# A change to a kernel

A Trainium2 kernel in Tile for eight cores. Each change is traced through the code before it is run; then its result is given, and at the end why.

## The inputs

From the reference program:

~~~python
D_MODEL = 2048
BATCH = 1
SEQ = 256
DEPTH = 2
GRID_W = 64
CTX_LEN = 256
N_MLA_HEADS = 8
Q_RANK = 512
KV_RANK = 256
QK_NOPE = 128
QK_ROPE = 64
V_HEAD = 128
QK_HEAD = QK_NOPE + QK_ROPE
ATTN_SCALE = QK_HEAD ** -0.5
MLA_IN = Q_RANK + KV_RANK + QK_ROPE
MLA_OUT = N_MLA_HEADS * V_HEAD
Q_BLOCK = 128
ROPE_AXIS = QK_ROPE // 2
ROPE_FREQS = ROPE_AXIS // 2
ROPE_THETA = 10000.0
POOL_WIDTH = D_MODEL // 2
POOL_WINDOWS = (2, 4, 8, 16)
POOL_GROUPS = len(POOL_WINDOWS)
POOL_GROUP = POOL_WIDTH // POOL_GROUPS
IN_WIDTH = MLA_IN + POOL_WIDTH
EVEN_MIX_WIDTH = MLA_OUT + POOL_WIDTH
FOURIER_GROUPS = 4
FOURIER_GROUP = D_MODEL // FOURIER_GROUPS
D_FF = 4 * D_MODEL
EPS = 1e-6
N_EVEN = (DEPTH + 1) // 2
N_ODD = DEPTH // 2
kernel_name = 'hybrid_mla_pool_fourier_dit'
_drawn_inputs = setup_float32
def setup_float32(seed: int = 0) -> dict:
    key = jax.random.key(0)
    ks = jax.random.split(key, 20)
    def nrm(k, shape, scale):
        return jax.random.normal(k, shape, jnp.float32) * scale
    return {
        'x': nrm(ks[0], (BATCH, SEQ, D_MODEL), 1.0),
        'c': nrm(ks[1], (BATCH, D_MODEL), 1.0),
        'ctx': nrm(ks[2], (BATCH, CTX_LEN, D_MODEL), 1.0),
        'c_ctx': nrm(ks[3], (D_MODEL,), 1.0),
        'w_mod': nrm(ks[4], (DEPTH, D_MODEL, 6 * D_MODEL), 0.5 * D_MODEL ** -0.5),
        'b_mod': nrm(ks[5], (DEPTH, 6 * D_MODEL), 0.02),
        'norm1': 1.0 + nrm(ks[6], (DEPTH, D_MODEL), 0.05),
        'norm2': 1.0 + nrm(ks[7], (DEPTH, D_MODEL), 0.05),
        'w_in': nrm(ks[8], (N_EVEN, D_MODEL, IN_WIDTH), D_MODEL ** -0.5),
        'q_norm': 1.0 + nrm(ks[9], (N_EVEN, Q_RANK), 0.05),
        'w_uq': nrm(ks[10], (N_EVEN, Q_RANK, N_MLA_HEADS * QK_HEAD), Q_RANK ** -0.5),
        'kv_norm': 1.0 + nrm(ks[11], (N_EVEN, KV_RANK), 0.05),
        'w_ukv': nrm(ks[12], (N_EVEN, KV_RANK, N_MLA_HEADS * (QK_NOPE + V_HEAD)), KV_RANK ** -0.5),
        'w_pool': nrm(ks[13], (N_EVEN, POOL_GROUPS, POOL_GROUP, POOL_GROUP), POOL_GROUP ** -0.5),
        'pool_scale': 1.0 + nrm(ks[14], (N_EVEN, POOL_WIDTH), 0.1),
        'w_out_even': nrm(ks[15], (N_EVEN, EVEN_MIX_WIDTH, D_MODEL), EVEN_MIX_WIDTH ** -0.5),
        'w_out_odd': nrm(ks[16], (N_ODD, D_MODEL, D_MODEL), D_MODEL ** -0.5),
        'w_mlp1': nrm(ks[17], (DEPTH, D_MODEL, D_FF), D_MODEL ** -0.5),
        'w_mlp2': nrm(ks[18], (DEPTH, D_FF, D_MODEL), D_FF ** -0.5),
        'final_norm': 1.0 + nrm(ks[19], (D_MODEL,), 0.05),
    }
def setup_float32(seed=0):
    import zlib
    import numpy as np
    out = dict(_drawn_inputs(seed))
    spreads = {}
    factors = {'ctx': 5.174,
     'norm1': 3.855,
     'q_norm': 8.0,
     'w_uq': 2.997,
     'kv_norm': 8.0,
     'pool_scale': 2.755,
     'norm2': 4.68}
    for name, (base, spread) in spreads.items():
        noise = np.random.default_rng([zlib.crc32(name.encode()), seed]).standard_normal(out[name].shape)
        drawn = base * np.exp(spread * noise) if base else spread * noise
        out[name] = __import__('jax').numpy.asarray(drawn.astype(out[name].dtype))
    for name, factor in factors.items():
        out[name] = (out[name] * factor).astype(out[name].dtype)
    return out
def setup_inputs():
    return {k: jnp.asarray(v).astype(jnp.bfloat16) for k, v in setup_float32(0).items()}
~~~

## The kernel

This version passes the check below. Lines that stand in the diff are not repeated here, as marked.

~~~python
import numpy as np
import concourse.bass as bass
import concourse.tile as tile
from concourse import mybir
BF = mybir.dt.bfloat16
F16 = mybir.dt.float16
U16 = mybir.dt.uint16
F32 = mybir.dt.float32
A = mybir.AluOpType
AF = mybir.ActivationFunctionType
AX = mybir.AxisListType
ALL8 = ("core_a", "core_b", "hbm")
GROUPS = [list(range(8))]
EPS = 1e-6
SCALE = 192.0 ** -0.5
def input_shard_spec():
    return {
        "w_mlp1": (None, None, ALL8),
        "w_mlp2": (None, None, ALL8),
        "w_out_even": (None, None, ALL8),
        "w_out_odd": (None, None, ALL8),
        "w_uq": (None, None, ALL8),
        "w_ukv": (None, None, ALL8),
        "w_pool": (None, ("core_a", "core_b"), None, "hbm"),
        "pool_scale": (None, ALL8),
        "norm1": (None, ALL8),
        "norm2": (None, ALL8),
        "final_norm": (ALL8,),
    }
def _tables():
    n = np.arange(256)
    row, col = n // 64, n % 64
    inv = 10000.0 ** (-2.0 * np.arange(16) / 32)
    ang = np.stack([row[:, None] * inv, col[:, None] * inv], 1)
    ang = np.broadcast_to(ang[:, :, None, :], (256, 2, 2, 16)).reshape(256, 64)
    cosT, sinT = np.cos(ang).T, np.sin(ang).T
    cs_q = np.concatenate([cosT, sinT], 0)
    cs_k = np.concatenate([cosT, sinT], 1)
    ab = np.zeros((64, 256))
    for m in range(64):
        ab[m, m] = ab[m, 64 + m] = 1.0
        a, h, f = m // 32, (m // 16) % 2, m % 16
        if h == 0:
            src, s = a * 32 + 16 + f, -1.0
        else:
            src, s = a * 32 + f, 1.0
        ab[src, 128 + m] = ab[src, 192 + m] = s
    mt = np.zeros((8, 256, 256))
    for r in range(8):
        w = (2, 4, 8, 16)[r // 2]
        for t in range(256):
            lo, hi = max(0, t - w // 2), min(256, t + w // 2)
            mt[r, lo:hi, t] += 1.0 / (hi - lo)
# ... lines 54 to 60 stand in the diff
def kernel(tc, ins, outs):
    nc = tc.nc
    out = outs[0]
    mm, act, vec = nc.tensor.matmul, nc.scalar.activation, nc.vector
    cs_q, cs_k, ab, mt, dft, dfs = _tables()
    f16 = lambda v, nm: nc.inline_tensor(np.ascontiguousarray(v).astype(np.float16), name=nm)
    d_csq, d_csk, d_ab = f16(cs_q, "t_csq"), f16(cs_k, "t_csk"), f16(ab, "t_ab")
    d_mt, d_dft, d_dfs = f16(mt, "t_mt"), f16(dft, "t_dft"), f16(dfs, "t_dfs")
    d_id16 = f16(np.eye(128), "t_id16")
    d_id32 = nc.inline_tensor(np.eye(128, dtype=np.float32), name="t_id32")
    pid = nc.sync.partition_id()
    ld = nc.sync.dma_start
    lds = nc.scalar.dma_start
    def gather(dst, src, pat="R p c -> S p R c"):
        with tc.collective(replica_groups=GROUPS, shared_outs=[dst], sems=1) as cc:
            (r,) = cc.sems
# ... lines 77 to 82 stand in the diff
    ):
        P_mm = lambda shape=(128, 512), dt=F32: psp.tile(list(shape), dt, name="mm", tag="mm", bufs=4)
        P_acc = lambda shape=(128, 512), dt=F32: psp.tile(list(shape), dt, name="acc", tag="acc", bufs=2)
        P_tp = lambda shape=(128, 512), dt=F32: psp.tile(list(shape), dt, name="tp", tag="tp", bufs=2)
        id32 = pp.tile([128, 128], F32, name="id32")
        id16 = pp.tile([128, 128], F16, name="id16")
        idb = pp.tile([128, 128], BF, name="idb")
        ones32 = pp.tile([128, 128], F32, name="ones32")
        ones16 = pp.tile([128, 128], F16, name="ones16")
        onesb = pp.tile([128, 8], BF, name="onesb")
        epst = pp.tile([128, 1], F32, name="epst")
        vec.memset(ones32[:], 1.0)
        vec.memset(ones16[:], 1.0)
        vec.memset(onesb[:], 1.0)
        vec.memset(epst[:], EPS)
        CC = pp.tile([128, 2, 16], BF, name="CC")
        lds(out=CC[:, 0, :], in_=ins["c"][0, :].rearrange("(p k) -> p k", p=128))
        lds(out=CC[:, 1, :], in_=ins["c_ctx"][:].rearrange("(p k) -> p k", p=128))
        lds(out=id16[:], in_=d_id16[:, :])
        lds(out=id32[:], in_=d_id32[:, :])
        vec.tensor_copy(idb[:], id32[:])
        SC = pp.tile([128, 16, 2], F16, name="SC")
        for s in range(2):
            act(SC[:, :, s], CC[:, s, :], AF.Silu)
        VR = pp.tile([128, 128], BF, name="VR")
        vec.memset(VR[:], 0.0)
        V = pp.tile([128, 48], F32, name="V")
# ... lines 110 to 119 stand in the diff
            for b in range(2):
                ld(out=VR[l * 12 + b * 6:l * 12 + b * 6 + 6, :],
                   in_=bsrc[:, bass.ds(pid, 1), b, :].rearrange("j r p -> j (r p)"))
        lds(out=VR[24:28, :], in_=ins["norm1"].rearrange("l (b p) -> (l b) p", b=2))
        lds(out=VR[28:32, :], in_=ins["norm2"].rearrange("l (b p) -> (l b) p", b=2))
        lds(out=VR[32:34, :], in_=ins["final_norm"].rearrange("(b p) -> b p", b=2))
        lds(out=VR[34:35, :], in_=ins["pool_scale"][:, :])
        lds(out=VR[35:39, :], in_=ins["q_norm"].rearrange("o (b p) -> (o b) p", b=4))
        lds(out=VR[39:41, :], in_=ins["kv_norm"].rearrange("o (b p) -> (o b) p", b=2))
        vps = P_tp((128, 128), BF)
        nc.tensor.transpose(vps[:], VR[:], idb[:])
        vec.tensor_copy(V[:], vps[:, 0:48])
# ... lines 132 to 159 stand in the diff
            ld(out=WL[:, q * 8:q * 8 + 8, :], in_=wi[:, q * 8:q * 8 + 8, bass.ds(pid * 128, 128)])
        WP = s1.tile([128, 16, 256], BF, name="WP")
        for q in range(4):
            ld(out=WP[:, q * 4:q * 4 + 4, :], in_=wi[:, q * 4:q * 4 + 4, bass.ds((pid // 2) * 256 + 832, 256)])
        WUQ = s1.tile([128, 4, 192], BF, name="WUQ")
        ld(out=WUQ[:], in_=ins["w_uq"][0].rearrange("(c p) n -> p c n", p=128))
        WUK = s1.tile([128, 2, 256], BF, name="WUK")
        ld(out=WUK[:], in_=ins["w_ukv"][0].rearrange("(c p) n -> p c n", p=128))
        WPO = s1.tile([128, 2, 128], BF, name="WPO")
        ld(out=WPO[:], in_=ins["w_pool"][0, 0].rearrange("(c p) n -> p c n", p=128))
        MT = s1.tile([128, 2, 256], F16, name="MT")
        ld(out=MT[:], in_=d_mt[bass.ds(pid, 1), :, :].rearrange("r (c p) t -> p (r c) t", p=128))
        CSQ = s1.tile([128, 256], F16, name="CSQ")
        ld(out=CSQ[:], in_=d_csq[:, :])
        CSK = s1.tile([64, 512], F16, name="CSK")
        ld(out=CSK[:], in_=d_csk[:, :])
        AB = s1.tile([64, 256], F16, name="AB")
        ld(out=AB[:], in_=d_ab[:, :])
        XO = s1.tile([128, 2, 256], BF, name="XO")
        ld(out=XO[:], in_=ins["x"][0].rearrange("(t p) n -> p t n", p=128)[:, :, bass.ds(pid * 256, 256)])
# ... lines 180 to 194 stand in the diff
                    kk = hh * 8 + k
                    nc.tensor.transpose(tp[:, k, :], xn[:, kk * 128:(kk + 1) * 128], id16[:])
                dst = HT[:, hh * 8:hh * 8 + 8, i * 128:(i + 1) * 128]
                if hh == 0:
                    vec.tensor_copy(dst, tp[:])
                else:
                    nc.scalar.copy(dst, tp[:])
        x0T = pp.tile([128, 2, 256], F32, name="x0T")
        tpo = P_tp((128, 2, 256), BF)
        for b in range(2):
            for t in range(2):
                nc.tensor.transpose(tpo[:, b, t * 128:(t + 1) * 128], XO[:, t, b * 128:(b + 1) * 128], idb[:])
        vec.tensor_copy(x0T[:], tpo[:])
        psL = P_acc()
        for k in range(16):
            R, b = k // 2, k % 2
            for s in range(2):
                hsl = HT[:, k, s * 256:(s + 1) * 256]
                a_, sh_ = R1[:, R, s * 4 + b:s * 4 + b + 1], R1[:, R, s * 4 + 2 + b:s * 4 + 3 + b]
                if k % 4 == 3:
                    act(hsl, hsl, AF.Identity, scale=a_, bias=sh_)
                else:
                    vec.tensor_scalar(hsl, hsl, a_, sh_, A.mult, A.add)
            mm(psL[:], lhsT=WL[:, k, :], rhs=HT[:, k, :], start=k == 0, stop=k == 15)
# ... lines 219 to 226 stand in the diff
            wv = WQ[:, c, 128:192].rearrange("p (a h f) -> p a h f", a=2, h=2)
            wr = WQ[:, c, 192:256].rearrange("p (a h f) -> p a h f", a=2, h=2)
            vec.tensor_scalar(wr[:, :, 0, :], wv[:, :, 1, :], -1.0, None, A.mult)
            vec.tensor_copy(wr[:, :, 1, :], wv[:, :, 0, :])
        WK = s1.tile([128, 2, 256], F16, name="WK")
        for c in range(2):
            vec.tensor_scalar(WK[:, c, :], WUK[:, c, :], V[:, 39 + c:40 + c], None, A.mult)
        pl = s1.tile([128, 2, 256], F16, name="pl")
        for t in range(2):
            ps = P_mm((128, 256))
            for k in range(16):
                mm(ps[:], lhsT=HT[:, k, t * 128:(t + 1) * 128], rhs=WP[:, k, :], start=k == 0, stop=k == 15)
            vec.tensor_copy(pl[:, t, :], ps[:])
        pld = s1.tile([128, 2, 256], F16, name="pld")
        for b in range(2):
            ps = P_mm((128, 256))
            for t in range(2):
                mm(ps[:], lhsT=pl[:, t, b * 128:(b + 1) * 128], rhs=MT[:, t, :], start=t == 0, stop=t == 1)
            vec.tensor_copy(pld[:, b, :], ps[:])
        pyS = s1.tile([128, 256], F16, name="pyS")
        ps = P_mm((128, 256))
# ... lines 248 to 255 stand in the diff
        nrm = P_tp((128, 6))
        for kb in range(4):
            for c in range(2):
                mm(nrm[:, kb:kb + 1], lhsT=sqk[:, c, kb * 128:(kb + 1) * 128], rhs=onesb[:, 0:1], start=c == 0, stop=c == 1)
        for qb in range(2):
            for c in range(4):
                mm(nrm[:, 4 + qb:5 + qb], lhsT=sqL[:, c, qb * 128:(qb + 1) * 128], rhs=onesb[:, 0:1], start=c == 0, stop=c == 3)
        rr = s1.tile([128, 6], F32, name="rr")
        act(rr[:, 0:4], nrm[:, 0:4], AF.Sqrt, scale=1.0 / 256, bias=epst[:])
        act(rr[:, 4:6], nrm[:, 4:6], AF.Sqrt, scale=1.0 / 512, bias=epst[:])
        vec.reciprocal(rr[:], rr[:])
        qsc = s1.tile([128, 2], F32, name="qsc")
        vec.tensor_scalar(qsc[:], rr[:, 4:6], SCALE, None, A.mult)
        dg = s1.tile([128, 4, 128], F16, name="dg")
        rkb = P_mm()
        for kb in range(4):
            vec.tensor_scalar(dg[:, kb, :], id16[:], rr[:, kb:kb + 1], None, A.mult)
            mm(rkb[:, kb * 128:(kb + 1) * 128], lhsT=ones16[:], rhs=dg[:, kb, :], start=True, stop=True)
        rkS = s1.tile([128, 512], F32, name="rkS")
        nc.scalar.copy(rkS[:], rkb[:])
        t12 = s1.tile([64, 2, 256], F16, name="t12")
        for h in range(2):
            vec.tensor_tensor(t12[:, h, :], latR[0:64, 6, 0:256], CSK[:, h * 256:(h + 1) * 256], A.mult)
        psk = P_mm()
        mm(psk[:, 0:256], lhsT=AB[:, 0:128], rhs=t12[:, 0, :], start=True, stop=False)
        mm(psk[:, 0:256], lhsT=AB[:, 128:256], rhs=t12[:, 1, :], start=False, stop=True)
        mm(psk[:, 256:512], lhsT=AB[:, 0:128], rhs=latR[0:64, 6, 256:512], start=True, stop=True)
        krD = s1.tile([128, 512], F16, name="krD")
        nc.scalar.copy(krD[:], psk[:])
        qnT = s1.tile([128, 2, 256], F16, name="qnT")
        for h in range(2):
            ps = P_mm((128, 256))
            for c in range(4):
                mm(ps[:], lhsT=WQ[:, c, h * 128:(h + 1) * 128], rhs=latR[:, c, 0:256], start=c == 0, stop=c == 3)
            if h == 0:
                vec.tensor_copy(qnT[:, 0, :], ps[:])
            else:
                vec.tensor_tensor(qnT[:, 1, :], ps[:], CSQ[:], A.mult)
        ps = P_mm()
        for c in range(2):
            mm(ps[:], lhsT=WK[:, c, 0:128], rhs=latR[:, 4 + c, :], start=c == 0, stop=c == 1)
        knT = s1.tile([128, 512], F16, name="knT")
        vec.tensor_tensor(knT[:], ps[:], rkS[:], A.mult)
        psv = P_mm((128, 4, 128))
        for kb in range(4):
            for c in range(2):
                mm(psv[:, kb, :], lhsT=latR[:, 4 + c, kb * 128:(kb + 1) * 128], rhs=WK[:, c, 128:256], start=c == 0, stop=c == 1)
        VV = s1.tile([128, 4, 128], F16, name="VV")
        for kb in range(4):
            act(VV[:, kb, :], psv[:, kb, :], AF.Copy, scale=rr[:, kb:kb + 1])
        PT = s1.tile([128, 4, 256], F16, name="PT")
        for qb in range(2):
            pss = P_mm()
            mm(pss[:], lhsT=qnT[:, 0, qb * 128:(qb + 1) * 128], rhs=knT[:], start=True, stop=False)
            mm(pss[:], lhsT=qnT[:, 1, qb * 128:(qb + 1) * 128], rhs=krD[:], start=False, stop=True)
            mx = s1.tile([128, 1], F32, name="mx", tag="mx", bufs=2)
            vec.reduce_max(mx[:], pss[:], axis=AX.X)
            nb = s1.tile([128, 1], F32, name="nb", tag="nb", bufs=2)
            vec.tensor_scalar(nb[:], mx[:], qsc[:, qb:qb + 1], -1.0, A.mult, A.mult)
            pr = s1.tile([128, 512], F16, name="pr", tag="pr", bufs=2)
            sm = s1.tile([128, 1], F32, name="sm", tag="sm", bufs=2)
            act(pr[:], pss[:], AF.Exp, scale=qsc[:, qb:qb + 1], bias=nb[:], accum_out=sm[:])
            vec.reciprocal(sm[:], sm[:])
            vec.tensor_scalar(pr[:], pr[:], sm[:], None, A.mult)
            tp = P_tp((128, 4, 128), F16)
            for kb in range(4):
                nc.tensor.transpose(tp[:, kb, :], pr[:, kb * 128:(kb + 1) * 128], id16[:])
            vec.tensor_copy(PT[:, :, qb * 128:(qb + 1) * 128], tp[:])
        pso = P_mm((128, 256))
        for kb in range(4):
# ... lines 326 to 343 stand in the diff
            for k in range(8):
                mm(ps[:], lhsT=WO[:, 8 + k, b * 128:(b + 1) * 128], rhs=pyR[:, k, :], start=k == 0, stop=False)
            for k in range(8):
                mm(ps[:], lhsT=WO[:, k, b * 128:(b + 1) * 128], rhs=atR[:, k, :], start=False, stop=k == 7)
            vec.scalar_tensor_tensor(x1T[:, b, :], ps[:], MD0[:, 0, b:b + 1], x0T[:, b, :], A.mult, A.add)
# ... lines 349 to 371 stand in the diff
            return st, r
        def bcast(v, nm, rows=None):
            d = s2.tile([128, 2, 128], F32, name="bd", tag="bd", bufs=2)
            ps = P_tp((128, 2, 128))
            for t in range(2):
                vec.tensor_scalar(d[:, t, :], id32[:], v[:, t:t + 1], None, A.mult)
                mm(ps[:, t, :], lhsT=ones32[:], rhs=d[:, t, :], start=True, stop=True)
# ... lines 379 to 513 stand in the diff
        fnb = bcast(V[:, 32:34], "fnb")
        x3R = pp.tile([128, 2, 256], F32, name="x3R")
        tp = P_tp((128, 2, 256))
        for t in range(2):
            for b in range(2):
                nc.tensor.transpose(tp[:, t, b * 128:(b + 1) * 128], x3T[:, b, t * 128:(t + 1) * 128], id32[:])
        nc.scalar.copy(x3R[:], tp[:])
        psY = [P_acc((128, 256)) for _ in range(2)]
        for p in range(4):
            for R in range(8):
                for jj in range(2):
                    for t in range(2):
# ... lines 526 to 532 stand in the diff
        for t in range(2):
            vec.scalar_tensor_tensor(x4[:, t, :], psY[t][:], r3sq[:, t:t + 1], g2b[:], A.mult, A.mult)
# ... lines 535 to 546 stand in the diff
        s2cm.__exit__(None, None, None)
~~~

## The check

Each version is built for the chip and then run in the instruction-level simulator with its race detector on. The run must end, and the outputs must be finite and agree with the reference within bounds. A version can fail by a data race, a semaphore race, a deadlock, NaN or inf, wrong values, a read of memory that it has not written, or a refusal by the build. The simulator fills memory that was never written with NaN and refuses most reads of bytes that still belong to an earlier tile. Tile gives a tile its slot at its first write; tiles of one tag take their slots in the order in which the code first writes them, while other ready work may be reordered; a deadlock over slots is found when the kernel is built. The race detector takes semaphore waits and drains, with what follows from them, as order. Queue order serves between TensorE's matmuls and transposes, except in the row-tile case below; on another engine it does not order a compute instruction's write after an earlier compute instruction's read, whatever the distance. It also counts as data races, when nothing orders them, two engines on one PSUM bank and 32-partition quadrant, reads included; two matmuls from different row tiles of one tiling mode into one bank and quadrant; and two Pool instructions in which different Q7 cores both read or both write the same 16 partitions, the cores being counted from each operand's start partition. A wait on an engine's compute instruction covers its earlier compute instructions. Most reads of SBUF or PSUM bytes last written under another tensor's name are refused, padding included.

## Change 1, to the kernel above

~~~diff
--- before.py
+++ after.py
@@ -54,7 +54,8 @@
             mt[r, t, t] -= 1.0
     k = np.arange(512)
     th = 2 * np.pi * (np.outer(k, k) % 512) / 512
-    dft = np.stack([np.cos(th), np.sin(th)], 0) / np.sqrt(512.0)
+    dft = np.stack([np.cos(th), np.sin(th)], 1) / np.sqrt(512.0)
+    dft = dft.reshape(512, 2, 2, 256).transpose(2, 0, 1, 3).reshape(2, 512, 512)
     tn = 2 * np.pi * (np.outer(n, n) % 256) / 256
     dfs = np.stack([np.cos(tn), -np.sin(tn)], 0) / 16.0
     return cs_q, cs_k, ab, mt, dft, dfs
@@ -77,6 +78,7 @@
             inc = cc.remote_dma_broadcast_einops(dst, src, remote_sem=r, repeat=pat)
             cc.wait_inc(r, inc, acquire=[dst])
     with (
+        tc.manual_schedule(engines={mybir.EngineType.SP}),
         tc.sbuf_pool(name="wp", bufs=1) as wp,
         tc.sbuf_pool(name="pp", bufs=1) as pp,
         tc.psum_pool(name="ps", bufs=1) as psp,
@@ -110,10 +112,12 @@
         s1cm = tc.sbuf_pool(name="s1", bufs=1)
         s1 = s1cm.__enter__()
         X = []
+        XB = s1.tile([128, 4, 2048], BF, name="XB", tag="XB")
         for i in range(4):
-            xt = s1.tile([128, 2048], BF, name=f"X{i}", tag=f"X{i}")
+            xt = XB[:, i, :]
             src = ins["x"][0] if i < 2 else ins["ctx"][0]
-            lds(out=xt[:], in_=src[(i % 2) * 128:(i % 2 + 1) * 128, :])
+            for h in range(2):
+                ld(out=xt[:, h * 1024:(h + 1) * 1024], in_=src[(i % 2) * 128:(i % 2 + 1) * 128, h * 1024:(h + 1) * 1024])
             X.append(xt)
         for l in range(2):
             bsrc = ins["b_mod"][l].rearrange("(j r b p) -> j r b p", j=6, r=8, b=2)
@@ -132,28 +136,39 @@
         bias_of = lambda l, j: V[:, l * 12 + j:l * 12 + j + 7:6]
         bias_all = lambda l: V[:, l * 12:l * 12 + 12].rearrange("p (b j) -> p j b", b=2)
         wm = [ins["w_mod"][l].rearrange("(p k) (j r n) -> p k j r n", p=128, j=6, r=8) for l in range(2)]
-        def mod_gemv(l, js, ns):
-            ps = P_tp((128, len(js), 2, ns))
-            for ji, j in enumerate(js):
+        def mod_load(l, js):
+            ws = []
+            for j in js:
                 for kq in range(4):
-                    w = wp.tile([128, 4, 256], BF, name="wm", tag="wm", bufs=8)
+                    w = wp.tile([128, 4, 256], BF, name="wm", tag="wm", bufs=16)
                     ld(out=w[:], in_=wm[l][:, kq * 4:kq * 4 + 4, j, bass.ds(pid, 1), :].rearrange("p k r n -> p k (r n)"))
-                    for k in range(4):
-                        for b in range(2):
-                            kk = kq * 4 + k
-                            mm(ps[:, ji, b, :], lhsT=w[:, k, b * 128:(b + 1) * 128], rhs=SC[:, kk, 0:ns],
-                               start=(ji == 0 and kk == 0 and b == 0), stop=(kk == 15), skip_group_check=True)
+                    ws.append(w)
+            return ws
+        def mod_mm(ws, n, ns):
+            ps = P_tp((128, n, 2, ns))
+            for ji in range(n):
+                for kk in range(16):
+                    w = ws[ji * 4 + kk // 4]
+                    for b in range(2):
+                        mm(ps[:, ji, b, :], lhsT=w[:, kk % 4, b * 128:(b + 1) * 128], rhs=SC[:, kk, 0:ns],
+                           start=(ji == 0 and kk == 0 and b == 0), stop=(kk == 15), skip_group_check=True)
             return ps
-        psA = mod_gemv(0, [0, 1], 2)
-        b1 = pp.tile([128, 2], F32, name="b1")
-        vec.tensor_scalar(b1[:], bias_of(0, 1), 1.0, None, A.add)
-        E1 = pp.tile([128, 2, 2, 2], F32, name="E1")
-        for s in range(2):
-            vec.tensor_tensor(E1[:, s, 0, :], psA[:, 1, :, s], b1[:], A.add)
-            vec.tensor_tensor(E1[:, s, 0, :], E1[:, s, 0, :], V[:, 24:26], A.mult)
-            vec.tensor_tensor(E1[:, s, 1, :], psA[:, 0, :, s], bias_of(0, 0), A.add)
-        R1 = pp.tile([128, 8, 8], F32, name="R1")
-        gather(R1[:], E1[:].rearrange("p a b c -> p (a b c)"))
+        def load_mlp(l):
+            w1, w2 = [], []
+            src = ins["w_mlp1"][l].rearrange("(c p) n -> p c n", p=128)
+            for jp in range(4):
+                w = wp.tile([128, 16, 256], BF, name=f"w1_{jp}", tag=f"w1_{jp}")
+                for q in range(8):
+                    ld(out=w[:, q * 2:q * 2 + 2, :], in_=src[:, q * 2:q * 2 + 2, jp * 256:(jp + 1) * 256])
+                w1.append(w)
+            src = ins["w_mlp2"][l].rearrange("(r j q) n -> q r j n", r=8, j=8)
+            for p in range(4):
+                w = wp.tile([128, 8, 2, 256], BF, name=f"w2_{p}", tag=f"w2_{p}")
+                for R in range(8):
+                    ld(out=w[:, R, :, :], in_=src[:, R, 2 * p:2 * p + 2, :])
+                w2.append(w)
+            return w1, w2
+        wA = mod_load(0, [0, 1])
         WL = s1.tile([128, 16, 128], BF, name="WL")
         wi = ins["w_in"][0].rearrange("(c p) n -> p c n", p=128)
         for q in range(2):
@@ -180,15 +195,27 @@
         WO = wp.tile([128, 16, 256], BF, name="WO", tag="WO")
         for q in range(4):
             ld(out=WO[:, q * 4:q * 4 + 4, :], in_=ins["w_out_even"][0].rearrange("(c p) n -> p c n", p=128)[:, q * 4:q * 4 + 4, :])
+        wB = mod_load(0, [2, 3, 4, 5])
+        w1, w2 = load_mlp(0)
+        psA = mod_mm(wA, 2, 2)
+        b1 = pp.tile([128, 2], F32, name="b1")
+        vec.tensor_scalar(b1[:], bias_of(0, 1), 1.0, None, A.add)
+        E1 = pp.tile([128, 2, 2, 2], F32, name="E1")
+        for s in range(2):
+            vec.tensor_tensor(E1[:, s, 0, :], psA[:, 1, :, s], b1[:], A.add)
+            vec.tensor_tensor(E1[:, s, 0, :], E1[:, s, 0, :], V[:, 24:26], A.mult)
+            vec.tensor_tensor(E1[:, s, 1, :], psA[:, 0, :, s], bias_of(0, 0), A.add)
+        R1 = pp.tile([128, 8, 8], F32, name="R1")
+        gather(R1[:], E1[:].rearrange("p a b c -> p (a b c)"))
         HT = s1.tile([128, 16, 512], F16, name="HT")
         for i in range(4):
             ss = s1.tile([128, 1], F32, name="ss", tag="ss", bufs=2)
             xn = s1.tile([128, 2048], F16, name="xn", tag="xn", bufs=2)
-            act(xn[:], X[i][:], AF.Square, accum_out=ss[:])
+            act(xn[:], X[i], AF.Square, accum_out=ss[:])
             rs = s1.tile([128, 1], F32, name="rs", tag="rs", bufs=2)
             act(rs[:], ss[:], AF.Sqrt, scale=1.0 / 2048, bias=epst[:])
             vec.reciprocal(rs[:], rs[:])
-            vec.tensor_scalar(xn[:], X[i][:], rs[:], None, A.mult)
+            vec.tensor_scalar(xn[:], X[i], rs[:], None, A.mult)
             for hh in range(2):
                 tp = P_mm((128, 8, 128), F16)
                 for k in range(8):
@@ -219,8 +246,9 @@
         latS = s1.tile([128, 512], F16, name="latS")
         vec.tensor_copy(latS[:, 0:256], psL[:, 0:256])
         nc.scalar.copy(latS[:, 256:512], psL[:, 256:512])
-        latR = s1.tile([128, 8, 512], F16, name="latR")
-        gather(latR[:], latS[:])
+        RB = s1.tile([128, 8192], F16, name="RB", tag="XB")
+        latR = RB[:, 0:4096].rearrange("p (r c) -> p r c", r=8)
+        gather(latR, latS[:])
         WQ = s1.tile([128, 4, 256], F16, name="WQ")
         for c in range(4):
             vec.tensor_scalar(WQ[:, c, 0:192], WUQ[:, c, :], V[:, 35 + c:36 + c], None, A.mult)
@@ -248,8 +276,8 @@
         for b in range(2):
             mm(ps[:], lhsT=WPO[:, b, :], rhs=pld[:, b, :], start=b == 0, stop=b == 1)
         vec.tensor_scalar(pyS[:], ps[:], V[:, 34:35], None, A.mult)
-        pyR = s1.tile([128, 8, 256], F16, name="pyR", tag="X0")
-        sqL = s1.tile([128, 8, 256], BF, name="sqL", tag="X2")
+        pyR = RB[:, 4096:6144].rearrange("p (r c) -> p r c", r=8)
+        sqL = s1.tile([128, 8, 256], BF, name="sqL", tag="xn", bufs=2)
         sqk = sqL[:, 4:8, :].rearrange("p (c h) t -> p c (h t)", c=2)
         vec.tensor_tensor(sqk, latR[:, 4:6, :], latR[:, 4:6, :], A.mult)
         act(sqL[:, 0:4, :], latR[:, 0:4, 0:256], AF.Square)
@@ -326,18 +354,14 @@
             mm(pso[:], lhsT=VV[:, kb, :], rhs=PT[:, kb, :], start=kb == 0, stop=kb == 3)
         atS = s1.tile([128, 256], F16, name="atS")
         vec.tensor_copy(atS[:], pso[:])
-        gather(pyR[:], pyS[:])
-        atR = s1.tile([128, 8, 256], F16, name="atR", tag="X1")
-        gather(atR[:], atS[:])
+        gather(pyR, pyS[:])
+        atR = RB[:, 6144:8192].rearrange("p (r c) -> p r c", r=8)
+        gather(atR, atS[:])
         MD0 = pp.tile([128, 4, 2], F32, name="MD0")
-        psB = mod_gemv(0, [2, 3, 4, 5], 1)
+        psB = mod_mm(wB, 4, 1)
         vec.tensor_tensor(MD0[:], psB[:, :, :, 0], bias_all(0)[:, 2:6, :], A.add)
         a2_0 = pp.tile([128, 2], F32, name="a2_0")
         vec.scalar_tensor_tensor(a2_0[:], MD0[:, 2, :], 1.0, V[:, 28:30], A.add, A.mult)
-        R2 = pp.tile([128, 8, 2], F32, name="R2")
-        gather(R2[:], MD0[:, 1, :])
-        sh2_0 = pp.tile([128, 16], BF, name="sh2_0")
-        vec.tensor_copy(sh2_0[:], R2[:].rearrange("p r b -> p (r b)"))
         x1T = pp.tile([128, 2, 256], F32, name="x1T")
         for b in range(2):
             ps = P_acc((128, 256))
@@ -349,23 +373,27 @@
         s1cm.__exit__(None, None, None)
         s2cm = tc.sbuf_pool(name="s2", bufs=1)
         s2 = s2cm.__enter__()
-        def send_x(xT, a):
-            S = s2.tile([128, 516], BF, name="S", tag="S", bufs=2)
-            for b in range(2):
-                act(S[:, b * 256:(b + 1) * 256], xT[:, b, :], AF.Copy, scale=a[:, b:b + 1])
+        def send_x(xT, a, sh, shs=1.0):
+            S = s2.tile([128, 520], BF, name="S", tag="S", bufs=2)
+            Sv = S[:, 0:516].rearrange("p (b c) -> p b c", b=2)
+            vec.memset(Sv[:, :, 257:258], 0.0)
+            vec.tensor_scalar(Sv[:, :, 256], sh, shs, None, A.mult)
+            act(Sv[:, 0, 0:256], xT[:, 0, :], AF.Copy, scale=a[:, 0:1])
+            vec.tensor_scalar(Sv[:, 1, 0:256], xT[:, 1, :], a[:, 1:2], None, A.mult)
             sq = s2.tile([128, 2, 256], BF, name="sq", tag="sq", bufs=2)
-            vec.tensor_tensor(sq[:], xT[:], xT[:], A.mult)
+            act(sq[:, 0, :], xT[:, 0, :], AF.Square)
+            vec.tensor_tensor(sq[:, 1, :], xT[:, 1, :], xT[:, 1, :], A.mult)
             ps = P_tp((128, 2))
             for t in range(2):
                 for b in range(2):
                     mm(ps[:, t:t + 1], lhsT=sq[:, b, t * 128:(t + 1) * 128], rhs=onesb[:, 0:1], start=b == 0, stop=b == 1)
-            vec.tensor_copy(S[:, 512:516].bitcast(F32), ps[:])
-            XR = s2.tile([128, 8, 516], BF, name="XR", tag="XR", bufs=2)
+            vec.tensor_copy(S[:, 516:520].bitcast(F32), ps[:])
+            XR = s2.tile([128, 8, 520], BF, name="XR", tag="XR", bufs=2)
             gather(XR[:].bitcast(U16), S[:].bitcast(U16))
             return XR
         def norm_of(XR, nm):
             st = pp.tile([128, 2], F32, name="st" + nm)
-            vec.tensor_reduce(st[:], XR[:, :, 512:516].bitcast(F32).rearrange("p r t -> p t r"), axis=AX.X, op=A.add)
+            vec.tensor_reduce(st[:], XR[:, :, 516:520].bitcast(F32).rearrange("p r t -> p t r"), axis=AX.X, op=A.add)
             act(st[:], st[:], AF.Sqrt, scale=1.0 / 2048, bias=epst[:])
             r = pp.tile([128, 2], F32, name="r" + nm)
             vec.reciprocal(r[:], st[:])
@@ -379,135 +407,109 @@
             o = pp.tile([128, 256], F32, name=nm)
             nc.scalar.copy(o[:], ps[:].rearrange("p t c -> p (t c)"))
             return o
-        def load_mlp(l):
-            w1, w2 = [], []
-            src = ins["w_mlp1"][l].rearrange("(c p) n -> p c n", p=128)
-            for jp in range(4):
-                w = wp.tile([128, 16, 256], BF, name=f"w1_{jp}", tag=f"w1_{jp}")
-                for q in range(4):
-                    ld(out=w[:, q * 4:q * 4 + 4, :], in_=src[:, q * 4:q * 4 + 4, jp * 256:(jp + 1) * 256])
-                w1.append(w)
-            src = ins["w_mlp2"][l].rearrange("(r j q) n -> q r j n", r=8, j=8)
-            for p in range(4):
-                w = wp.tile([128, 8, 2, 256], BF, name=f"w2_{p}", tag=f"w2_{p}")
-                for R in range(8):
-                    ld(out=w[:, R, :, :], in_=src[:, R, 2 * p:2 * p + 2, :])
-                w2.append(w)
-            return w1, w2
-        def bias_gemv(w1, sh, nm):
-            ps = P_tp((128, 8))
-            for j in range(8):
-                for k in range(16):
-                    mm(ps[:, j:j + 1], lhsT=w1[j // 2][:, k, (j % 2) * 128:(j % 2) * 128 + 128], rhs=sh[:, k:k + 1],
-                       start=k == 0, stop=k == 15)
-            o = pp.tile([128, 8], F32, name=nm)
-            vec.tensor_copy(o[:], ps[:])
-            return o
-        def mlp1(XR, w1, bb, invr):
+        def mlp1(XR, w1, invr):
             AR = []
             for p in range(4):
                 aS = s2.tile([128, 2, 256], BF, name="aS", tag="aS", bufs=2)
                 for jj in range(2):
                     j = 2 * p + jj
-                    ps = P_mm((128, 256))
+                    ps = P_mm((128, 257))
                     for k in range(16):
+                        c = (k % 2) * 258
                         mm(ps[:], lhsT=w1[p][:, k, jj * 128:(jj + 1) * 128],
-                           rhs=XR[:, k // 2, (k % 2) * 256:(k % 2) * 256 + 256], start=k == 0, stop=k == 15)
+                           rhs=XR[:, k // 2, c:c + 257], start=k == 0, stop=k == 15)
                     t = s2.tile([128, 256], F32, name="tz", tag="tz", bufs=2)
-                    vec.scalar_tensor_tensor(t[:], invr[:], bb[:, j:j + 1], ps[:], A.mult, A.add)
+                    vec.scalar_tensor_tensor(t[:], invr[:], ps[:, 256:257], ps[:, 0:256], A.mult, A.add)
                     vec.scalar_tensor_tensor(aS[:, jj, :], t[:], 0.0, t[:], A.max, A.mult)
                 ar = s2.tile([128, 8, 512], BF, name=f"AR{p}", tag=f"AR{p}")
                 gather(ar[:], aS[:].rearrange("p a t -> p (a t)"))
                 AR.append(ar)
             return AR
-        w1, w2 = load_mlp(0)
-        XR1 = send_x(x1T, a2_0)
-        bb0 = bias_gemv(w1, sh2_0, "bb0")
+        XR1 = send_x(x1T, a2_0, MD0[:, 1, :])
+        wC = mod_load(1, [1, 0, 2, 3])
         st1, r1 = norm_of(XR1, "1")
         invr1 = bcast(st1, "invr1")
-        AR = mlp1(XR1, w1, bb0, invr1)
+        AR = mlp1(XR1, w1, invr1)
         r1sq = pp.tile([128, 2], F32, name="r1sq")
         vec.tensor_tensor(r1sq[:], r1[:], r1[:], A.mult)
         r1b = bcast(r1sq, "r1b")
         MD1 = pp.tile([128, 6, 2], F32, name="MD1")
-        psC = mod_gemv(1, [1, 0, 2, 4, 3, 5], 1)
-        for ji, j in enumerate([1, 0, 2, 4, 3, 5]):
-            vec.tensor_tensor(MD1[:, j, :], psC[:, ji, :, 0], bias_of(1, j), A.add)
         a1_1 = pp.tile([128, 2], F32, name="a1_1")
-        vec.scalar_tensor_tensor(a1_1[:], MD1[:, 1, :], 1.0, V[:, 26:28], A.add, A.mult)
         a2_1 = pp.tile([128, 2], F32, name="a2_1")
-        vec.scalar_tensor_tensor(a2_1[:], MD1[:, 4, :], 1.0, V[:, 30:32], A.add, A.mult)
-        E3 = pp.tile([128, 2, 2], F32, name="E3")
-        vec.tensor_copy(E3[:, 0, :], MD1[:, 0, :])
-        vec.tensor_copy(E3[:, 1, :], MD1[:, 3, :])
+        def mod1(ws, js):
+            ps = mod_mm(ws, len(js), 1)
+            for ji, j in enumerate(js):
+                vec.tensor_tensor(MD1[:, j, :], ps[:, ji, :, 0], bias_of(1, j), A.add)
         psY = [P_acc((128, 256)) for _ in range(2)]
-        for p in range(4):
+        def mlp2(p):
             for R in range(8):
                 for jj in range(2):
                     for b in range(2):
                         mm(psY[b][:], lhsT=w2[p][:, R, jj, b * 128:(b + 1) * 128], rhs=AR[p][:, R, jj * 256:(jj + 1) * 256],
                            start=(p == 0 and R == 0 and jj == 0), stop=(p == 3 and R == 7 and jj == 1))
+        for p in range(3):
+            mlp2(p)
+        mod1(wC[0:8], [1, 0])
+        vec.scalar_tensor_tensor(a1_1[:], MD1[:, 1, :], 1.0, V[:, 26:28], A.add, A.mult)
+        mlp2(3)
         x2T = pp.tile([128, 2, 256], F32, name="x2T")
         for b in range(2):
             vec.scalar_tensor_tensor(x2T[:, b, :], psY[b][:], MD0[:, 3, b:b + 1], r1b[:], A.mult, A.mult)
             vec.tensor_tensor(x2T[:, b, :], x2T[:, b, :], x1T[:, b, :], A.add)
-        R3 = pp.tile([128, 8, 4], F32, name="R3")
-        gather(R3[:], E3[:].rearrange("p a b -> p (a b)"))
-        sh1_1 = pp.tile([128, 16], BF, name="sh1_1")
-        sh2_1 = pp.tile([128, 16], BF, name="sh2_1")
-        vec.tensor_copy(sh1_1[:].rearrange("p (r b) -> p r b", b=2), R3[:, :, 0:2])
-        vec.tensor_copy(sh2_1[:].rearrange("p (r b) -> p r b", b=2), R3[:, :, 2:4])
-        XR2 = send_x(x2T, a1_1)
-        WOO = wp.tile([128, 16, 256], BF, name="WOO", tag="WO")
-        for q in range(4):
-            ld(out=WOO[:, q * 4:q * 4 + 4, :], in_=ins["w_out_odd"][0].rearrange("(c p) n -> p c n", p=128)[:, q * 4:q * 4 + 4, :])
-        DF = wp.tile([128, 2, 4, 512], F16, name="DF")
-        for s in range(2):
-            ld(out=DF[:, s, :, :], in_=d_dft[s].rearrange("(c p) k -> p c k", p=128))
+        XR2 = send_x(x2T, a1_1, MD1[:, 0, :], 16.0)
+        wD = mod_load(1, [4, 5])
+        DF = wp.tile([128, 4, 512], F16, name="DF")
+        for q in range(2):
+            ld(out=DF[:, 2 * q:2 * q + 2, :], in_=d_dft[bass.ds(pid % 2, 1), q * 256:(q + 1) * 256, :].rearrange("r (c p) k -> p (r c) k", p=128))
         DS = wp.tile([128, 2, 2, 256], F16, name="DS")
         for s in range(2):
             ld(out=DS[:, s, :, :], in_=d_dfs[s].rearrange("(c p) k -> p c k", p=128))
+        WOO = wp.tile([128, 16, 256], BF, name="WOO", tag="WO")
+        for q in range(8):
+            ld(out=WOO[:, q * 2:q * 2 + 2, :], in_=ins["w_out_odd"][0].rearrange("(c p) n -> p c n", p=128)[:, q * 2:q * 2 + 2, :])
         w1b, w2b = load_mlp(1)
-        G = s2.tile([128, 16, 2, 256], F16, name="G")
-        for g in range(4):
-            for kb in range(4):
-                ps = P_mm((128, 2, 256))
-                for s in range(2):
-                    for d in range(4):
-                        mm(ps[:, s, :], lhsT=DF[:, s, d, kb * 128:(kb + 1) * 128], rhs=WOO[:, g * 4 + d, :], start=d == 0, stop=d == 3)
-                if kb % 2 == 0:
-                    nc.scalar.copy(G[:, g * 4 + kb, :, :], ps[:])
-                else:
-                    vec.tensor_copy(G[:, g * 4 + kb, :, :], ps[:])
-        c0 = P_tp((128, 2))
-        for b in range(2):
-            for k in range(16):
-                mm(c0[:, b:b + 1], lhsT=G[:, k, 0, b * 128:(b + 1) * 128], rhs=sh1_1[:, k:k + 1], start=k == 0, stop=k == 15)
-        c0s = pp.tile([128, 2], F32, name="c0s")
-        vec.scalar_tensor_tensor(c0s[:], c0[:], 16.0, MD1[:, 2, :], A.mult, A.mult)
-        vec.tensor_tensor(x2T[:, :, 0], x2T[:, :, 0], c0s[:], A.add)
+        mod1(wC[8:16], [2, 3])
+        XG = s2.tile([128, 2, 520], BF, name="XG")
+        vpid = nc.vector.partition_id()
+        vec.tensor_copy(XG[:], XR2[:, bass.ds((vpid // 2) * 2, 2), :].bitcast(BF))
         st2, r2 = norm_of(XR2, "2")
         pf = s2.tile([128, 2, 512], F16, name="pf")
         for t in range(2):
             ps = P_mm()
-            for k in range(16):
-                c = (k % 2) * 256 + t * 128
-                mm(ps[:], lhsT=XR2[:, k // 2, c:c + 128], rhs=G[:, k, :, :].rearrange("p s n -> p (s n)"), start=k == 0, stop=k == 15)
+            for k in range(4):
+                c = (k % 2) * 258 + t * 128
+                mm(ps[:], lhsT=XG[:, k // 2, c:c + 128], rhs=DF[:, k, :], start=k == 0, stop=k == 3)
             act(pf[:, t, 0:256], ps[:, 0:256], AF.Copy, scale=r2[:, t:t + 1])
             vec.tensor_scalar(pf[:, t, 256:512], ps[:, 256:512], r2[:, t:t + 1], None, A.mult)
-        x3T = pp.tile([128, 2, 256], F32, name="x3T")
-        for b in range(2):
-            ps = P_acc((128, 256))
+        fS = s2.tile([128, 2, 256], F16, name="fS")
+        for b in range(2):
+            ps = P_mm((128, 256))
             for t in range(2):
                 for s in range(2):
                     mm(ps[:], lhsT=pf[:, t, s * 256 + b * 128:s * 256 + b * 128 + 128], rhs=DS[:, s, t, :],
-                       start=(t == 0 and s == 0), stop=(t == 1 and s == 1))
+                       start=(t == 0 and s == 0), stop=False)
+            for k in range(4):
+                c = (k % 2) * 258 + 256
+                mm(ps[:, 0:1], lhsT=DF[:, k, b * 128:(b + 1) * 128], rhs=XG[:, k // 2, c:c + 1], start=False, stop=k == 3, skip_group_check=True)
+            if b == 0:
+                vec.tensor_copy(fS[:, b, :], ps[:])
+            else:
+                nc.scalar.copy(fS[:, b, :], ps[:])
+        fR = s2.tile([128, 8, 512], F16, name="fR", tag="AR0")
+        gather(fR[:], fS[:].rearrange("p b t -> p (b t)"))
+        mod1(wD, [4, 5])
+        vec.scalar_tensor_tensor(a2_1[:], MD1[:, 4, :], 1.0, V[:, 30:32], A.add, A.mult)
+        x3T = pp.tile([128, 2, 256], F32, name="x3T")
+        for b in range(2):
+            ps = P_acc((128, 256))
+            for k in range(16):
+                mm(ps[:], lhsT=WOO[:, k, b * 128:(b + 1) * 128], rhs=fR[:, k // 2, (k % 2) * 256:(k % 2) * 256 + 256],
+                   start=k == 0, stop=k == 15)
             vec.scalar_tensor_tensor(x3T[:, b, :], ps[:], MD1[:, 2, b:b + 1], x2T[:, b, :], A.mult, A.add)
-        XR3 = send_x(x3T, a2_1)
-        bb1 = bias_gemv(w1b, sh2_1, "bb1")
+        XR3 = send_x(x3T, a2_1, MD1[:, 3, :])
         st3, r3 = norm_of(XR3, "3")
         invr3 = bcast(st3, "invr3")
-        AR = mlp1(XR3, w1b, bb1, invr3)
+        AR = mlp1(XR3, w1b, invr3)
         r3sq = pp.tile([128, 2], F32, name="r3sq")
         vec.tensor_tensor(r3sq[:], r3[:], r3[:], A.mult)
         g2b = bcast(MD1[:, 5, :], "g2b")
@@ -526,7 +528,8 @@
                         c = jj * 256 + t * 128
                         mm(psY[t][:], lhsT=AR[p][:, R, c:c + 128], rhs=w2b[p][:, R, jj, :],
                            start=(p == 0 and R == 0 and jj == 0), stop=(p == 3 and R == 7 and jj == 1))
-        S = s2.tile([128, 516], BF, name="S", tag="S", bufs=2)
+        S = s2.tile([128, 520], BF, name="S", tag="S", bufs=2)
+        vec.memset(S[:, 512:516], 0.0)
         x4 = s2.tile([128, 2, 256], F32, name="x4")
         x4q = s2.tile([128, 2, 256], F32, name="x4q")
         ss4 = s2.tile([128, 2], F32, name="ss4")
@@ -535,12 +538,12 @@
             vec.tensor_tensor(x4[:, t, :], x4[:, t, :], x3R[:, t, :], A.add)
             act(x4q[:, t, :], x4[:, t, :], AF.Square, accum_out=ss4[:, t:t + 1])
             vec.tensor_tensor(S[:, t * 256:(t + 1) * 256], x4[:, t, :], fnb[:], A.mult)
-        vec.tensor_copy(S[:, 512:516].bitcast(F32), ss4[:])
-        FR = s2.tile([128, 8, 516], BF, name="XR", tag="XR", bufs=2)
+        vec.tensor_copy(S[:, 516:520].bitcast(F32), ss4[:])
+        FR = s2.tile([128, 8, 520], BF, name="XR", tag="XR", bufs=2)
         gather(FR[:].bitcast(U16), S[:].bitcast(U16))
         st4, r4 = norm_of(FR, "4")
         for t in range(2):
-            O = s2.tile([128, 8, 256], BF, name=f"O{t}")
+            O = s2.tile([128, 8, 256], BF, name=f"O{t}", tag=f"AR{t}")
             vec.tensor_scalar(O[:, 0:4, :], FR[:, 0:4, t * 256:(t + 1) * 256], r4[:, t:t + 1], None, A.mult)
             act(O[:, 4:8, :], FR[:, 4:8, t * 256:(t + 1) * 256], AF.Copy, scale=r4[:, t:t + 1])
             ld(out=out[0, t * 128:(t + 1) * 128, :], in_=O[:].rearrange("p r n -> p (r n)"))
~~~

### Trace

1. Hunks in order.
- `_tables`: `dft` is stacked on axis 1 and reordered to (2,512,512).
- The SP schedule becomes manual.
- X0..X3 become one `XB` tile, loaded by SP halves.
- `mod_gemv` splits into `mod_load` (tag `wm`, 16 slots) and `mod_mm`. `load_mlp` moves early.
- `latR`, `pyR` and `atR` become views of `RB`, tag `XB`. `sqL` moves to tag `xn`.
- The R2 and R3 gathers and the bias GEMVs go. `S`/`XR` rows grow to 520, with a shift column in each half.
- `mlp1` runs N=257 matmuls.
- The Fourier part drops `G`, and adds `XG`, `fS`, and `fR` on tag `AR0`.
- The final `S` is 520 wide. O0 and O1 use tags AR0 and AR1.

2. `dft`: (512,2,512) reshapes to (512,2,2,256) = [c,s,h,j]; the transpose gives [h,c,s,j]. Row h is then [c][s*256+j]. Core pid needs half `pid % 2` of its group, which the DF load selects. For q=0, rows 0..255 land in DF[:,0:2]; for q=1, rows 256..511 land in DF[:,2:4]. Chunk k holds feature k*128+p. The table is consistent.

3. Can SP in program order deadlock on `wm`? wA takes tiles 0..7 and wB takes 8..23. The load of tile 16 needs tile 0 released by `mod_mm(wA, 2, 2)`. That needs only wA, SC (loaded through the ACT queue) and a `tp` slot held by `vps`, whose VR loads precede on SP. wC (24..39) needs wB, read by psB, whose inputs all precede on SP. wD (40..47) needs `mod1(wC[0:8], ...)`, which comes earlier in code. WOO waits for x1T's matmuls; w1b and w2b wait for mlp1 and `mlp2(3)`. Each wait points backwards, so no cycle forms.

4. `XB`: 4*2048*2 = 16384 B; `RB`: 8192*2 = 16384 B. Views 0:4096, 4096:6144 and 6144:8192 are latR [8,512], pyR [8,256] and atR [8,256], disjoint. RB's first write is `gather(latR, latS[:])`, after all X reads. The gather declares `shared_outs=[dst]` and waits with `acquire=[dst]`. `sqL` is 4096 B like `xn`, and is its tag's fifth tile. All bytes read are written under RB or sqL.

5. Space in bytes.
- wp: wm 32768, w1 32768, w2 32768, WO 8192, DF 4096, DS 2048 = 112640.
- s1: loads 35840, HT 16384, xn 8192, latS to pyS 6656, dg to atS 12800, small tiles about 384 = 80256.
- pp: about 18600, of which five x tiles are 10240 and five broadcasts 5120.
The total is about 211500 against about 208 KiB. It fits by about 1.5 KB. s2 is smaller than s1.

6. `S`: `Sv` covers 0:516 as two halves of 258. Columns 0..255 are data, 256 the shift, 257 zero; 516:520 hold two fp32 sums. All 520 are written. The sums start at byte 1032, a multiple of 4.

7. `mlp1`: k=0 reads columns 0:257, k=1 reads 258:515, and k=15 reads rank 7's 258:515. The output is 257*4 = 1028 B, within one bank. Column 256 becomes W1^T·shift, the old `bb`. The vector op takes `ps[:, 0:256]` as its only PSUM tensor and `ps[:, 256:257]` as a pointer scalar; the Trainium skill's PSUM page says pointer scalars do not count against the one-PSUM-input limit. Legal, and the value is the same invr*bb + ps.

8. Fourier values: the group of ranks 2g, 2g+1 is `bass.ds((vpid // 2) * 2, 2)`. pf is tokens by [cos 256 | sin 256]. Each fS[b] sums four DS products, then adds DF-cos times column 256 into `ps[:, 0:1]`. A constant over 256 tokens transforms to 256/16 = 16 times itself at token 0, matching `shs` 16.0. WOO rows k*128+p meet fR[:, k//2, (k%2)*256...]. The removed c0s correction is thereby replaced, and the gate is MD1[:,2] as before.

9. fR, the second AR0 and O0 follow on tag AR0, each after its predecessor's readers in code. MD1 columns 0/1, 2/3 and 4/5 are written before XR2, x3T/XR3 and a2_1/g2b respectively. This order holds.

10. What does the XG copy carry? `vec.tensor_copy(XG[:], XR2[:, bass.ds((vpid // 2) * 2, 2), :].bitcast(BF))` takes all 520 columns as BF. XR2 is already BF, so the bitcast changes nothing. Columns 516:520 are the halves of fp32 sums of squares written by `vec.tensor_copy(S[:, 516:520].bitcast(F32), ps[:])`. The gather moved those bytes with `.bitcast(U16)`, so no float meaning was given to them there. Here the Vector engine reads them as bf16 numbers.

11. Can such a half be non-finite? The high half is an ordinary number. The low half is sixteen mantissa bits; it is inf or NaN as bf16 when bits 14..7 are all ones, about 1 in 256 if those bits spread. Each sum adds 256 bf16 squares of very different exponents, so low mantissa bits are populated. One core copies 128 partitions * 2 ranks * 2 tokens = 512 such halves: about two expected hits per core. Four distinct groups give 2048 halves, so a clean draw is very unlikely.

12. Do they reach the output? pf reads columns up to 255 of each half, and the shift matmul reads 256 and 514. Columns 516:520 of XG are read by nothing, and norm_of reads XR2 as F32. The output therefore stays finite; the fault is a NaN or inf passing through a float copy on the way. Whether that stops the run depends on the simulator flagging non-finite values in engine operands, which no printed line settles.

13. Weighing: slots, space (tight), operand legality and arithmetic close. The one unclosed place is the XG copy of raw fp32 halves as bf16, where non-finite patterns are nearly certain while the gathers carefully avoid them. The forecast is a stop on NaN or inf there. A pass remains possible if only outputs are examined, since XG's tail is never used.

Verdict before the run: it produces NaN or inf (chance of passing: 36 in 100).

### Result

The version produced NaN or inf.

~~~text
concourse.bass_interp.WorkerFailure: Worker process crashed during simulation: 1 (exit code 1), 2 (exit code 1), 3 (exit code 1), 4 (exit code 1), 5 (exit code 1), 6 (exit code 1), 7 (exit code 1), 8 (exit code 1)
Worker 1 raised bass_rust.NonfiniteError: XR_1407 has 3 nan elements, 0.0022536057692307695%
(The other workers' errors are in this exception's `raised`, and on stderr.)
~~~

## Trying a fix

Steps 10 to 12 found this. The 3 NaN elements at 0.0022536% imply 133120 elements, 128 * 2 * 520, exactly the `XG` copy's operand from `XR2` (`XR_1407`). Read as bf16, the copy must stop at column 516; `norm_of` still needs the sums as F32.

~~~diff
--- before.py
+++ after.py
@@ -470,7 +470,7 @@
         w1b, w2b = load_mlp(1)
         mod1(wC[8:16], [2, 3])
-        XG = s2.tile([128, 2, 520], BF, name="XG")
+        XG = s2.tile([128, 2, 516], BF, name="XG")
         vpid = nc.vector.partition_id()
-        vec.tensor_copy(XG[:], XR2[:, bass.ds((vpid // 2) * 2, 2), :].bitcast(BF))
+        vec.tensor_copy(XG[:], XR2[:, bass.ds((vpid // 2) * 2, 2), 0:516].bitcast(BF))
         st2, r2 = norm_of(XR2, "2")
         pf = s2.tile([128, 2, 512], F16, name="pf")
~~~

The copy now reads only data, shift and zero columns, all real bf16 values; the matmuls read `XG` no further than column 514. No other printed float operand covers columns 516:520 as bf16: `mlp1` stops at 515 and the final scaling at 512. Space shrinks slightly. The remaining risk is a fault hidden behind the stop, in the Fourier part, the `AR0` reuse or the end of the run; the trace's arithmetic there holds, so a pass is likely. Chance of passing: 83 in 100.

The patched version stopped with an error in the simulator.

~~~text
concourse.bass_interp.WorkerFailure: Worker process crashed during simulation: 1 (exit code 1), 2 (exit code 1), 3 (exit code 1), 4 (exit code 1), 5 (exit code 1), 6 (exit code 1), 7 (exit code 1), 8 (exit code 1)
Worker 1 raised RuntimeError: Attempt to read from psum tensor mm_1607 but that data is in the middle of an accumulation group.
(The other workers' errors are in this exception's `raised`, and on stderr.)
~~~

### A second try, on top of the first

The first fault is gone: the stop on NaN in `XR_1407` no longer occurs, and a second one that it hid shows. `mm_1607` is a `P_mm` tile. Of the printed `P_mm` groups after the `XG` copy, only the one read into `fS` is left open. Its four DS products write 256 columns, all with `stop=False`; the only matmul with a stop, at k == 3, writes `ps[:, 0:1]` with `skip_group_check=True`. The group is therefore still open when `fS[:, b, :]` is copied. The change's `stop=False` on the full-width products set this off. A repair can end on a matmul over all 256 columns. Placing the shift products after t == 0 lets them add to an open column 0, and the last DS product closes every column. The sum is mathematically unchanged. The `pf` and `mlp1` groups already close at full width.

~~~diff
--- before.py
+++ after.py
@@ -488,8 +488,9 @@
                 for s in range(2):
                     mm(ps[:], lhsT=pf[:, t, s * 256 + b * 128:s * 256 + b * 128 + 128], rhs=DS[:, s, t, :],
-                       start=(t == 0 and s == 0), stop=False)
-            for k in range(4):
-                c = (k % 2) * 258 + 256
-                mm(ps[:, 0:1], lhsT=DF[:, k, b * 128:(b + 1) * 128], rhs=XG[:, k // 2, c:c + 1], start=False, stop=k == 3, skip_group_check=True)
+                       start=(t == 0 and s == 0), stop=(t == 1 and s == 1))
+                if t == 0:
+                    for k in range(4):
+                        c = (k % 2) * 258 + 256
+                        mm(ps[:, 0:1], lhsT=DF[:, k, b * 128:(b + 1) * 128], rhs=XG[:, k // 2, c:c + 1], start=False, stop=False, skip_group_check=True)
             if b == 0:
                 vec.tensor_copy(fS[:, b, :], ps[:])
~~~

Each bank now opens with one full-width matmul, takes four one-column additions while open, and closes with a full-width matmul before the copy into `fS`. Every product still occurs once, with its written-bits set by the opening matmul. The overlapping outputs keep the matmuls in order. What remains is a fault further on, in the gather into `fR`, the second MLP or the reuse of `AR0` and `AR1`; a pass is likely. Chance of passing: 85 in 100.

The patched version passed the check.

The passing run confirms the two patches together; the first was not passed alone, and the patched version was not run on a chip. They remove what the check refused, without added waits or a part of the change given up. On hardware both only quiet the check: the first leaves out columns of `XG` that nothing reads, and the second moves a stop flag and changes the order of the additions in column 0, with the same products. "Space shrinks slightly" is false: 2064 bytes pad to 2080, as before.

## Why change 1 failed

The rule comes from the first message: a NaN in an operand that the Vector engine reads as a float ends the run, used or not. Before the change, the printed lines read the raw sums through `.bitcast(F32)` or `.bitcast(U16)` only, and the Fourier matmuls took slices of `XR2` within its data columns.

The second message gives the other rule: PSUM data that is read must not be in the middle of an accumulation group. The kernel before the change closed the Fourier groups with a full-width matmul, `stop=(t == 1 and s == 1)`, and kept the shift correction out of them: the Vector engine added `c0s` to column 0 of `x2T`, earlier in the code. The Trainium skill's PSUM page says that the last-matmul flag has no observable effect on the hardware, so this is a rule of the simulator.

On a chip only the checker objects: no instruction reads columns 516:520 of `XG`, and `norm_of` reads the sums from `XR2` as fp32.

The trace in hindsight. The forecast was right, and by the real cause. Step 10 decided it by reading the copy's dtype against the writer's, and step 11 gave the odds. One detail of step 3 is false: tag `tp` has two slots and `psA` is its second tile, so it needs no slot that `vps` holds, and only the `b_mod` loads of `VR` are on SP. Its conclusion, that no cycle forms, stands.

Step 12 left open whether the simulator stops on a non-finite operand that nothing uses; it does. Step 13 is false where it calls the `XG` copy "the one unclosed place". Step 8 recounts the values of `fS` rightly but passes over the flags: the full-width products had lost their stop, and the second run ended there.

Step 5's total, 112640 + 80256 + 18600 = 211496 against about 208 KiB, recounts, and the version built. The patched version ran to the end with outputs within bounds, which bears out the Fourier values of step 8 and the reuse of `AR0` in step 9.

To carry over. When a packed row holds fp32 bits beside bf16 data, check every new read that covers those bytes for the dtype in which it reads them; a low half read as bf16 can be NaN and stops the simulator even if nothing uses the copy. When matmuls of different widths share an accumulation group, see that no data still in the middle of the group is read, which the simulator refuses, as here with the stop on a last full-width matmul; finding one fault does not close the lines after it.
